# A change to a kernel

A Trainium2 kernel in raw Bass. Each change is traced through the code before it is run; then its result is given, and at the end why.

## The inputs

From the reference program:

~~~python
D_MODEL = 2048
BATCH = 1
SEQ = 256
DEPTH = 1
CHUNK = 64
EPS = 1e-6
SSM_EXPAND = 2
D_INNER = SSM_EXPAND * D_MODEL
SSM_HEAD_DIM = 64
SSM_HEADS = D_INNER // SSM_HEAD_DIM
SSM_GROUPS = 8
SSM_HPG = SSM_HEADS // SSM_GROUPS
SSM_STATE = 128
SSM_CONV = 4
CONV_DIM = D_INNER + 2 * SSM_GROUPS * SSM_STATE
ATTN_HEAD_DIM = 128
ATTN_Q_HEADS = 16
ATTN_KV_HEADS = 4
ATTN_QPK = ATTN_Q_HEADS // ATTN_KV_HEADS
ATTN_SCALE = ATTN_HEAD_DIM ** -0.5
IDX_HEADS = 16
IDX_HEAD_DIM = 64
IDX_SCALE = (IDX_HEAD_DIM ** -0.5) * (IDX_HEADS ** -0.5)
TOPK_MAX = 256
Q_BLOCK = 128
N_BRANCHES = 2
D_FF = 2 * D_MODEL
FFN_CONV = 3
IN_SPLITS = (D_INNER, CONV_DIM, SSM_HEADS,
             ATTN_Q_HEADS * ATTN_HEAD_DIM, ATTN_KV_HEADS * ATTN_HEAD_DIM, ATTN_KV_HEADS * ATTN_HEAD_DIM,
             IDX_HEADS * IDX_HEAD_DIM, IDX_HEAD_DIM, IDX_HEADS,
             N_BRANCHES * D_MODEL)
D_IN_PROJ = sum(IN_SPLITS)
kernel_name = "hybrid_ssd_dsa_gated_sandwich"
def setup_inputs(seed: int = 0) -> dict:
    key = jax.random.key(seed)
    ks = jax.random.split(key, 24)
    f32 = jnp.float32
    nrm = lambda k, shape, fan_in: jax.random.normal(k, shape, f32) * (fan_in ** -0.5)
    gain = lambda k: 1.0 + 0.02 * jax.random.normal(k, (DEPTH, D_MODEL), f32)
    dt0 = jnp.exp(jax.random.uniform(ks[9], (DEPTH, SSM_HEADS), f32) * (math.log(0.1) - math.log(0.001)) + math.log(0.001))
    dt_bias = dt0 + jnp.log(-jnp.expm1(-dt0))
    a_log = jnp.log(jax.random.uniform(ks[10], (DEPTH, SSM_HEADS), f32, 1.0, 16.0))
    return {
        "x": jax.random.normal(ks[0], (BATCH, SEQ, D_MODEL), f32),
        "norm_mix_pre": gain(ks[1]),
        "norm_mix_post": gain(ks[2]),
        "norm_ffn_pre": gain(ks[3]),
        "norm_ffn_post": gain(ks[4]),
        "w_in": nrm(ks[5], (DEPTH, D_MODEL, D_IN_PROJ), D_MODEL),
        "b_gate": 0.01 * jax.random.normal(ks[6], (DEPTH, N_BRANCHES * D_MODEL), f32),
        "conv_xbc_w": nrm(ks[7], (DEPTH, SSM_CONV, CONV_DIM), SSM_CONV),
        "conv_xbc_b": 0.01 * jax.random.normal(ks[8], (DEPTH, CONV_DIM), f32),
        "dt_bias": dt_bias,
        "a_log": a_log,
        "d_skip": 1.0 + 0.02 * jax.random.normal(ks[11], (DEPTH, SSM_HEADS), f32),
        "ssm_norm": 1.0 + 0.02 * jax.random.normal(ks[12], (DEPTH, D_INNER), f32),
        "w_ssm_out": nrm(ks[13], (DEPTH, D_INNER, D_MODEL), D_INNER),
        "w_attn_out": nrm(ks[14], (DEPTH, ATTN_Q_HEADS * ATTN_HEAD_DIM, D_MODEL), ATTN_Q_HEADS * ATTN_HEAD_DIM),
        "w_mix_out": nrm(ks[15], (DEPTH, D_MODEL, D_MODEL), D_MODEL),
        "w_up": nrm(ks[16], (DEPTH, D_MODEL, 2 * D_FF), D_MODEL),
        "conv_ffn_w": nrm(ks[17], (DEPTH, FFN_CONV, 2 * D_FF), FFN_CONV),
        "conv_ffn_b": 0.01 * jax.random.normal(ks[18], (DEPTH, 2 * D_FF), f32),
        "w_down": nrm(ks[19], (DEPTH, D_FF, D_MODEL), D_FF),
    }
def setup_inputs(seed=0):
    import zlib
    import numpy as np
    out = dict(_drawn_inputs(seed))
    spreads = {}
    factors = {'norm_mix_post': 3.354,
     'norm_ffn_pre': 3.55,
     'norm_ffn_post': 4.975,
     'b_gate': 8.0,
     'conv_xbc_b': 5.074,
     'd_skip': 5.215,
     'ssm_norm': 3.513,
     'conv_ffn_b': 7.095}
    for name, (base, spread) in spreads.items():
        noise = np.random.default_rng([zlib.crc32(name.encode()), seed]).standard_normal(out[name].shape)
        drawn = base * np.exp(spread * noise) if base else spread * noise
        out[name] = __import__('jax').numpy.asarray(drawn.astype(out[name].dtype))
    for name, factor in factors.items():
        out[name] = (out[name] * factor).astype(out[name].dtype)
    return out
~~~

## The kernel

This version passes the check below. Parts that the changes do not touch are left out, as marked.

~~~python
from contextlib import ExitStack
import concourse.bass as bass
from concourse import mybir
F32 = mybir.dt.float32
F32R = mybir.dt.float32r
BF16 = mybir.dt.bfloat16
ALU = mybir.AluOpType
ACT = mybir.ActivationFunctionType
AXIS = mybir.AxisListType
P = 128
T = 256
D = 2048
KT = D // P
# ... lines 14 to 45 left out
HALF, TILE = {}, {}
_h = _t = 0
for _name, _halves, _tiles in (("Q", 136, 32), ("S", 320, 80), ("G", 128, 16), ("O", 192, 16), ("M", 64, 8),
                               ("U", 256, 64), ("D", 128, 8)):
    HALF[_name], TILE[_name] = _h, _t
# ... lines 51 to 53 left out
V_HALVES, V_TILES = 16, 3
UNCOPIED = V_TILES + 32
IDX_BANK = (5, 6, 7, 4)
LEAD = 3
# ... lines 58 to 71 left out
WIDE = 512
V_WIDE = WIDE + IDXH
KD_BANK = 5
BY_T, LAST_SPLITS = 8, HALF["D"] + 64 - 4
H2_TURNS = [range(6)] + [(2 * j + 4, 2 * j + 5) for j in range(1, 6)] + [(), ()]
class Links:
# ... lines 78 to 85 left out
    def enter(self, i, first, per):
        self.start, self.per, self.shift = self.n, per, (i - first) * per
# ... lines 88 to 90 left out
def build(nc, x, norm_mix_pre, norm_mix_post, norm_ffn_pre, norm_ffn_post, w_in, b_gate, conv_xbc_w,
# ... lines 92 to 94 left out
    with ctx:
# ... lines 96 to 108 left out
        RH, RY, RO, RG = 0, 32 * K, 96 * K, 128 * K
# ... lines 110 to 120 left out
        stat, at = place("stat", [P, 3, 16], F32, at)
        mt_b, _ = place("mt_b", [P, 2, 3 * P], F32, at)
        both, _ = place("both", [P, 2, WIDE], F32, at)
# ... lines 124 to 133 left out
        h_s, _ = place("h_s", [P, KT, 2 * T], F32R, RH)
# ... lines 135 to 142 left out
        out_t, _ = place("out_t", [P, 2, D], F32, RO)
# ... lines 144 to 146 left out
        gate, _ = place("gate", [P, 2, 2 * D], F32, RG)
        gained, _ = place("gained", [P, 2, D], F32, RG)
        x2, _ = place("x2", [P, 2, D], F32, RG + 16 * K)
# ... lines 150 to 155 left out
        x_rows, at = place("x_rows", [P, 2, D], F32, RY + 32 * K)
        x_again, at = place("x_again", [P, 2, D], F32, RY)
        mix_gain, at = place("mix_gain", [P, D], F32, at)
        mix_junk, at = place("mix_junk", [P, WIDE], F32, at)
        diag2, _ = place("diag2", [P, 2, P], F32, at)
        ffn_gain, at = place("ffn_gain", [P, D], F32, RH + 16 * K)
# ... lines 162 to 204 left out
        bank = [ctx.enter_context(nc.psum_tensor(f"bank{b}", [P, 512], F32)) for b in range(8)]
# ... lines 206 to 208 left out
        hi_done, lo_done, half_used = sem("hi_done"), sem("lo_done"), sem("half_used")
        main_out, tile_out = sem("main_out"), sem("tile_out")
# ... lines 211 to 238 left out
        front_done, g_scaled, x2_pool, rb_mm, rb_out, u_scaled = (sem(n) for n in (
            "front_done", "g_scaled", "x2_pool", "rb_mm", "rb_out", "u_scaled"))
# ... lines 241 to 257 left out
        def _(sp):
# ... lines 259 to 309 left out
            with sp.Fori(0, QH // 2) as i:
                for m in range(4):
                    plain(win, m, i * 256 + Q0, i * 4 + (u + m), m)
            u = HALF["S"] // 2
            with sp.Fori(0, GROUPS) as i:
# ... lines 315 to 319 left out
            u = HALF["G"] // 2
            with sp.Fori(0, GROUPS) as i:
                for m in range(8):
                    wide(win, m, i * WIDE + GATE0, i * 8 + (u + m), m % 4)
            u = HALF["O"] // 2
            with sp.Fori(0, 4) as i:
# ... lines 326 to 329 left out
            u = HALF["M"] // 2
            with sp.Fori(0, 4) as i:
                for m in range(8):
                    wide(wmix, m, i * WIDE, i * 8 + (u + m), m % 4)
            u = HALF["U"] // 2
            with sp.Fori(0, 32) as i:
                for m in range(4):
                    two(wup, m, i, i * 4 + (u + m), m)
            u = HALF["D"] // 2
            with sp.Fori(0, 4) as i:
# ... lines 340 to 348 left out
        def _(pool):
# ... lines 350 to 355 left out
            pool.memset(stat[:, 0, 0:8], 0.0)
# ... lines 357 to 373 left out
            for name, a in rows.items():
                src = rows_of(a)
                r0, n = PAR[name], src.shape[0]
                for b in range(r0 // P, (r0 + n - 1) // P + 1):
                    lo, hi = max(r0, b * P), min(r0 + n, b * P + P)
                    pool.dma_start(par_rows[lo - b * P:hi - b * P, b, :], src[lo - r0:hi - r0, :]).then_inc(par_in, 16)
                    loads += 1
            assert loads == PAR_LOADS, loads
            pool.wait_ge(tile_out, V_TILES + 1)
# ... lines 383 to 411 left out
            pool.wait_ge(tile_out, 18)
            stage_attention(0)
            stage_ssd(0)
            with pool.Fori(1, GROUPS) as i:
# ... lines 416 to 424 left out
            with pool.Fori(0, GROUPS) as i:
                pool.wait_ge(tile_out, i * 2 + TILE["G"])
# ... lines 427 to 434 left out
            for n in range(4):
                s, rows = n // 2, slice(64 * (n % 2), 64 * (n % 2) + 64)
                pool.wait_ge(half_used, HALF["M"] - 16 + 6 * n)
                pool.dma_start(x_again[rows, s, :], x_view[rows, s, :]).then_inc(x_again_in, 16)
            pool.wait_ge(half_used, HALF["M"] + 6)
            pool.dma_start(mix_gain[:], norm_mix_post.rearrange("a d -> (a d)").partition_broadcast(P)).then_inc(gain_in[0], 16)
            pool.wait_ge(half_used, HALF["U"])
            pool.dma_start(ffn_gain[:], norm_ffn_post.rearrange("a d -> (a d)").partition_broadcast(P)).then_inc(gain_in[1], 16)
            pool.wait_ge(x_again_in, 64)
            pool.wait_ge(tile_out, TILE["M"] + 8)
            pool.wait_ge(inverted, 1)
            for n, (q, t) in enumerate(((1, 1), (3, 0), (3, 1))):
# ... lines 447 to 449 left out
                else:
                    link(pool.tensor_scalar(gained[:, t, at], gained[:, t, at], stat[:, 0, 12 + t:13 + t], None, ALU.mult))
                    linked()
                pool.tensor_tensor(x2[:, t, at], gained[:, t, at], x_again[:, t, at], ALU.add).then_inc(x2_pool, 1)
            pool.wait_ge(rb_out, 1)
            with pool.Fori(0, 16) as i:
                for k in range(2):
                    for t in range(2):
                        pool.wait_ge(tile_out, i * 4 + (TILE["U"] + 2 * k + t + 1))
# ... lines 459 to 461 left out
        def _(act):
# ... lines 463 to 467 left out
            def split(i, per, c):
                slot, m = (c // 2) % 4, c % 2
                first = isinstance(i, int) and isinstance(c, int) and i == 0 and c < 2
                if first and c == 0:
                    act.wait_ge(raw_first, 16)
                elif m == 0 or first:
                    act.wait_ge(raw_in[slot], i * (LOADS * 2 * per) + 16 * (LOADS * (c // 8 + 1) - (1 if slot == 0 else 0)))
                last = isinstance(i, int) and i == 1 and c >= LAST_SPLITS
                if not last and (not isinstance(i, int) or i * per + c >= 4):
                    act.wait_ge(half_used, i * per + (c - 3))
                if last:
                    act.activation(last_hi[:, c % 4, :], raw[:, slot, 2 * m:2 * m + 2, :].rearrange("p k c -> p (k c)"),
                                   ACT.Copy).then_inc(hi_done, 1)
                elif isinstance(i, int) and c < V_HALVES:
                    act.activation(v_hi[:, c % 4, 0:WIDE], raw[:, slot, 2 * m:2 * m + 2, :].rearrange("p k c -> p (k c)"), ACT.Copy)
                    if c % 4 == 0:
                        act.wait_ge(idx_in[c // 4], 16)
                    act.activation(v_hi[:, c % 4, WIDE:V_WIDE], idx_raw[:, c, :], ACT.Copy).then_inc(hi_done, 1)
                elif isinstance(i, int) and c < V_HALVES + 8:
                    act.activation(w_hi[:, c % 4, :, 0:P], raw[:, slot, 2 * m:2 * m + 2, 0:P], ACT.Copy).then_inc(hi_done, 1)
                else:
                    act.activation(w_hi[:, c % 4, :, :], raw[:, slot, 2 * m:2 * m + 2, :], ACT.Copy).then_inc(hi_done, 1)
            def main_copy(i, halves, tiles, h, n, b):
                act.wait_ge(half_used, i * halves + (h + 1))
                if not isinstance(i, int) or i * tiles + n >= 2:
                    act.wait_ge(tile_out, i * tiles + (n - 1))
                act.activation(tmp[:, n % 2, :], bank[b][:, 0:T], ACT.Copy).then_inc(main_out, 1)
# ... lines 495 to 503 left out
            for kt in range(4):
                h_hi_of(kt)
                if kt < 3:
                    split(0, 0, kt)
            def x_square(q):
# ... lines 509 to 513 left out
                act.activation(junk[:, 0, 0:WIDE], x_rows[:, 0, X_CHUNK * q:X_CHUNK * q + X_CHUNK], ACT.Square,
                               accum_out=stat[:, 0, 2 * q:2 * q + 1]).then_inc(x_sq, 1)
            def normed_hi_of(kt):
                act.wait_ge(normed, kt + 1)
                act.activation(h_s[:, kt, 0:T], yn[:, kt % 2, :], ACT.Copy).then_inc(normed_hi, 1)
            for j in range(V_HALVES):
                split(0, 0, j + LEAD)
# ... lines 521 to 524 left out
                if j == 13:
                    act.wait_ge(x_sums, 1)
                    act.activation(stat[:, 0, 14:16], stat[:, 0, 8:10], ACT.Sqrt, scale=1.0 / D,
                                   bias=eps[:, 0:1]).then_inc(x_rms, 1)
            for p in range(1, 8):
                for j in range(8):
                    split(0, 0, 8 * p + 8 + j + LEAD)
# ... lines 532 to 563 left out
            with act.Fori(0, 4) as i:
                for j in range(16):
                    split(i, 16, 72 + j + LEAD)
                    if j % 8 == 1:
                        act.wait_ge(normed, i * 2 + (8 + j // 8 + 1))
                        act.activation(h_s[:, bass.ds(i * 2 + (8 + j // 8), 1), 0:T].rearrange("p a t -> p (a t)"),
# ... lines 570 to 574 left out
            H, N = HALF["S"], TILE["S"]
            def attention_exp(i, a):
                act.wait_ge(lg_done, i * 2 + (a + 1))
                act.activation(prob[:, a, 0:P], prob[:, a, 0:P], ACT.Exp, bias=stats[:, a, 2:3], accum_out=stats[:, a, 4:5])
                act.activation(prob[:, a, P:3 * P], prob[:, a, P:3 * P], ACT.Exp, bias=stats[:, a, 3:4],
                               accum_out=stats[:, a, 5:6]).then_inc(exp_done, 1)
# ... lines 581 to 588 left out
            def first_tap(i, k, tile):
                for t in range(2):
                    act.wait_ge(tile_out, i * 10 + (N + 2 * k + t + 1))
# ... lines 592 to 597 left out
            def z_tanh(i, k):
                for t in range(2):
                    act.wait_ge(tile_out, i * 10 + (N + 2 * k + t + 1))
# ... lines 601 to 611 left out
            with act.Fori(0, GROUPS) as i:
                for j in range(40):
                    split(i, 40, H + j + LEAD)
# ... lines 615 to 646 left out
            H, N = HALF["G"], TILE["G"]
            with act.Fori(0, GROUPS) as i:
                for j in range(16):
                    split(i, 16, H + j + LEAD)
                    if j < 4:
# ... lines 652 to 655 left out
                        act.activation(sq[:, j % 2, :], tile_of(y_raw, i * 4 + j), ACT.Square).then_inc(sq_done, 1)
# ... lines 657 to 666 left out
                        act.activation(dst, yn[:, (j + 1) % 2, :], ACT.Copy).then_inc(yn_hi, 1)
            H, N = HALF["O"], TILE["O"]
            def merged_hi(c):
                for n in range(4):
                    kt = c * 4 + n
                    act.wait_ge(m_mm, c * 4 + (n + 1))
                    dst = h_s[:, kt, 0:T] if isinstance(c, int) else (
                        h_s[:, bass.ds(kt, 1), 0:T].rearrange("p a t -> p (a t)"))
                    act.activation(dst, bank[4 + n][:, 0:T], ACT.Copy, scale=0.5).then_inc(m_hi, 1)
            def branch_turn(i, before):
                for j in range(48):
                    split(i, 48, H + j + LEAD)
                    if before is not None and j == 7:
                        merged_hi(before)
                    if j in (2, 4, 6, 8):
                        t, b = (j // 2 - 1) % 2, (j - 2) // 4
                        at = gate[:, t, bass.ds(i * WIDE + D * b, WIDE)]
                        act.activation(at, at, ACT.Tanh, scale=0.5).then_inc(gate_tanh, 1)
            act.wait_ge(tile_out, N)
            branch_turn(0, None)
            with act.Fori(1, 4) as i:
                branch_turn(i, i - 1)
            H, N = HALF["M"], TILE["M"]
            def wide_sq(i, per, h, n, k, use, junk, roots=False):
                for t in range(2):
                    q = i * 4 + (2 * k + t)
                    if t == 0:
                        act.wait_ge(front_done, i * 2 + (2 * (use // 2) * 2 + k + 1))
                    else:
                        act.wait_ge(half_used, i * per + (h + 1))
                    act.wait_ge(main_out, i * 4 + (n - UNCOPIED + 2 * k + t))
                    dst = stat[:, use, q:q + 1] if isinstance(q, int) else stat[:, use, bass.ds(q, 1)]
                    act.activation(junk[:], bank[2 * k + t][:], ACT.Square, accum_out=dst).then_inc(main_out, 1)
                    if roots:
                        root_of(use, t)
            def root_of(use, t):
                act.wait_ge(summed, use + t + 1)
                act.activation(stat[:, use, 10 + t:11 + t], stat[:, use, 8 + t:9 + t], ACT.Sqrt, scale=1.0 / D,
                               bias=eps[:, 0:1]).then_inc(rooted, 1)
            def root(use):
                act.wait_ge(summed, use + 1)
                act.activation(stat[:, use, 10:12], stat[:, use, 8:10], ACT.Sqrt, scale=1.0 / D,
                               bias=eps[:, 0:1]).then_inc(rooted, 1)
# ... lines 710 to 729 stand in the diff
                q, t = (n // 2 + 1) % 4, n % 2
                if (q, t) in ((1, 1), (3, 0), (3, 1)):
                    act.wait_ge(x2_pool, 1 if q == 1 else 2 + t)
                else:
                    act.wait_ge(x2_done, (4 + t, 1, 2 + t)[q])
                if n:
                    act.wait_ge(x2_sq, n)
                act.activation(mix_junk[:], x2[:, t, WIDE * q:WIDE * q + WIDE], ACT.Square,
                               accum_out=stat[:, 1, 2 * q + t:2 * q + t + 1]).then_inc(x2_sq, 1)
            def h2_hi_of(kt):
                act.wait_ge(h2_mm, kt + 1)
                act.activation(o_s[:, kt, 0:T], bank[4 + kt % 4][:, 0:T], ACT.Copy,
                               scale=col("ffn_pre", kt)).then_inc(h2_hi, 1)
            H, N = HALF["U"], TILE["U"]
            def ffn_first(f, k):
                for t in range(2):
                    act.wait_ge(u_scaled, f * 2 + (t + 1))
                    act.activation(fcc[:, t, :], fpad[:, k, t, 2:2 + T], ACT.Identity,
                                   scale=col("ffn_w", f + (2 * 64 + 32 * t)), bias=col("ffn_b", f + 32 * t)).then_inc(f_first, 1)
            def ffn_gelu(f):
                act.wait_ge(f_taps, f * 2 + 1)
                act.activation(fg[:], fcc[:, 0, :], ACT.Gelu_apprx_tanh).then_inc(f_gelu, 1)
            def ffn_hi(f):
                act.wait_ge(f_act, f + 1)
                dst = y_s[:, f, 0:T] if isinstance(f, int) else y_s[:, bass.ds(f, 1), 0:T].rearrange("p a t -> p (a t)")
                act.activation(dst, fa[:], ACT.Copy).then_inc(f_hi, 1)
            def ffn_turn(i, turn):
                for k in range(2):
                    f = i * 2 + (k - 1)
                    for j in range(8):
                        if turn == 0 and k == 0:
                            for kt in H2_TURNS[j]:
                                h2_hi_of(kt)
                        split(i, 16, H + 8 * k + j + LEAD)
                        if turn == 0:
                            if 6 <= 8 * k + j < 14:
                                x2_square(8 * k + j - 6)
                            if (k, j) == (1, 6):
                                root(1)
                        elif turn == 1 and k == 0:
                            if j == 0:
                                act.wait_ge(rb_mm, 1)
                                act.activation(rstd[:], bank[4][:, 0:T], ACT.Copy).then_inc(rb_out, 1)
# ... lines 773 to 794 left out
            with act.Fori(2, 16) as i:
                ffn_turn(i, 2)
            H, N = HALF["D"], TILE["D"]
            def down_turn(i, last):
                for k in range(2):
                    for j in range(32):
                        if not last or 32 * k + j + LEAD < 64:
                            split(i, 64, H + 32 * k + j + LEAD)
# ... lines 803 to 810 left out
                    wide_sq(i, 64, H + 32 * k + 31, N, k, 2, ffn_junk, last and k == 1)
            with act.Fori(0, 1) as i:
# ... lines 813 to 815 left out
        def _(dve):
            links = Links(dve, dve_link)
            link, linked = links.link, links.linked
            def lo(i, per, c):
                dve.wait_ge(hi_done, i * per + (c + 1))
                of_raw = raw[:, (c // 2) % 4, 2 * (c % 2):2 * (c % 2) + 2, :]
                if isinstance(i, int) and i == 1 and c >= LAST_SPLITS:
                    dve.tensor_tensor(last_lo[:, c % 4, :], of_raw.rearrange("p k c -> p (k c)"),
                                      last_hi[:, c % 4, :].bitcast(F32), ALU.subtract).then_inc(lo_done, 1)
                elif isinstance(i, int) and c < V_HALVES:
                    dve.tensor_tensor(v_lo[:, c % 4, 0:WIDE], of_raw.rearrange("p k c -> p (k c)"),
                                      v_hi[:, c % 4, 0:WIDE].bitcast(F32), ALU.subtract)
                    dve.tensor_tensor(v_lo[:, c % 4, WIDE:V_WIDE], idx_raw[:, c, :], v_hi[:, c % 4, WIDE:V_WIDE].bitcast(F32),
                                      ALU.subtract).then_inc(lo_done, 1)
                elif isinstance(i, int) and c < V_HALVES + 8:
                    dve.tensor_tensor(w_lo[:, c % 4, :, 0:P], of_raw[:, :, 0:P], w_hi[:, c % 4, :, 0:P].bitcast(F32),
                                      ALU.subtract).then_inc(lo_done, 1)
                else:
                    dve.tensor_tensor(w_lo[:, c % 4, :, :], of_raw, w_hi[:, c % 4, :, :].bitcast(F32),
                                      ALU.subtract).then_inc(lo_done, 1)
            def evac(i, per, n, b, dst, skip=V_TILES):
                dve.wait_ge(main_out, i * per + (n - skip + 1))
                dve.tensor_tensor(dst, bank[b][:, T:2 * T], tmp[:, n % 2, :], ALU.add).then_inc(tile_out, 1)
# ... lines 839 to 842 left out
            def x_square(q):
# ... lines 844 to 849 left out
                link(dve.tensor_tensor_reduce(out=junk[:, 1, 0:WIDE], in0=at, in1=at, scale=1.0, scalar=0.0, op0=ALU.mult,
                                              op1=ALU.add, accum_out=stat[:, 0, 2 * q + 1:2 * q + 2]))
# ... lines 852 to 859 left out
            def normed_lo_of(kt, y):
                part = (lambda c: h_s[:, kt, c:c + T]) if isinstance(kt, int) else (
                    lambda c: h_s[:, bass.ds(kt, 1), c:c + T].rearrange("p a t -> p (a t)"))
                dve.wait_ge(normed_hi, kt + 1)
                dve.tensor_tensor(part(T), yn[:, y, :], part(0).bitcast(F32), ALU.subtract).then_inc(normed_split, 1)
            def evac_normed(i, per, n, b, dsts):
                marks = []
                for t in range(2):
                    dve.wait_ge(main_out, i * per + (n + t - V_TILES + 1))
                    marks.append(link(dve.tensor_tensor(dsts[t], bank[b + t][:, T:2 * T], tmp[:, (n + t) % 2, :], ALU.add)))
                for t in range(2):
                    linked(marks[t])
                    dve.tensor_tensor(dsts[t], dsts[t], rstd[:], ALU.mult).then_inc(tile_out, 1)
            dve.wait_ge(consts, 1)
            dve.wait_ge(mix_out, 1)
            for kt in range(4):
                h_lo_of(kt)
                if kt < 3:
                    lo(0, 0, kt)
# ... lines 879 to 898 left out
            for j in range(V_HALVES):
                lo(0, 0, j + LEAD)
# ... lines 901 to 904 left out
                if j == 12:
                    linked()
                    dve.wait_ge(x_sq, 4)
                    dve.tensor_reduce(stat[:, 0, 8:10], stat[:, 0, 0:8].rearrange("p (n t) -> p t n", t=2), AXIS.X,
                                      ALU.add).then_inc(x_sums, 1)
                if j == 14:
                    dve.wait_ge(x_rms, 1)
                    dve.reciprocal(stat[:, 0, 10:12], stat[:, 0, 14:16]).then_inc(x_inv, 1)
            dve.wait_ge(x_inv, 1)
            for t in range(2):
                dve.tensor_scalar(diag1[:, t, :], ident[:], stat[:, 0, 10 + t:11 + t], None, ALU.mult).then_inc(diag1_done, 1)
            dve.wait_ge(half_used, V_HALVES)
            for t in range(2):
                root = stat[:, 0, 10 + t:11 + t]
                for k in range(2):
                    ins = dve.tensor_scalar(v_tok[:, 2 * k:2 * k + 2, P * t:P * t + P],
                                            bank[2 * t + k][:, 0:T].rearrange("p (k d) -> p k d", k=2), root, None, ALU.mult)
                    if (t, k) == (1, 0):
                        ins.then_inc(tile_out, 1)
                dve.tensor_scalar(dw_tok[:, t, 64:64 + IDXH], bank[2 * t + 1][:, T:T + IDXH], root, root, ALU.mult,
                                  ALU.mult).then_inc(tile_out, 1)
            for p in range(1, 8):
                for j in range(8):
# ... lines 928 to 931 left out
                    lo(0, 0, 8 * p + 8 + j + LEAD)
# ... lines 933 to 973 left out
                if p == 1:
                    dve.wait_ge(main_out, 1)
                    link(dve.tensor_tensor(dt_w[:], bank[KD_BANK][:, T:2 * T], tmp[:, V_TILES % 2, :], ALU.add))
                    linked()
                    dve.tensor_tensor(dt_w[:], dt_w[:], rstd[:], ALU.mult).then_inc(tile_out, 1)
# ... lines 979 to 985 left out
            with dve.Fori(0, 4) as i:
                links.enter(i, 0, 14)
                for j in range(16):
# ... lines 989 to 993 left out
                    lo(i, 16, 72 + j + LEAD)
# ... lines 995 to 1011 left out
            H, N = HALF["S"], TILE["S"]
            def attention_logits(i, a):
                for n, (c0, c1) in enumerate(((0, P), (P, 3 * P))):
                    last = dve.tensor_tensor_reduce(out=prob[:, a, c0:c1], in0=of_head[a][:, c0:c1], in1=score[:, c0:c1],
                                                    scale=ATTN_SCALE, scalar=TAKEN, op0=ALU.add, op1=ALU.max,
                                                    accum_out=stats[:, a, n:n + 1])
# ... lines 1018 to 1090 left out
            with dve.Fori(0, GROUPS) as i:
                links.enter(i, 0, 16)
                for j in range(40):
                    if j == 2:
                        dve.wait_ge(misc_ready, i * MISC_S + (MISC_Q + 2))
                    lo(i, 40, H + j + LEAD)
# ... lines 1097 to 1138 left out
            H, N = HALF["G"], TILE["G"]
# ... lines 1140 to 1142 left out
            def gate_out(i, k):
                dve.wait_ge(half_used, i * 32 + (H + 16 * k + 16))
                dve.wait_ge(bias_in, i * 32 + (16 * k + 16))
                for t in range(2):
                    dve.tensor_tensor(gate[:, t, bass.ds(i * (2 * WIDE) + WIDE * k, WIDE)], bank[2 * k + t][:], gate_bias[:],
                                      ALU.add).then_inc(tile_out, 1)
            with dve.Fori(0, GROUPS // 2) as i:
                links.enter(i, 0, 2)
                for k in range(2):
                    for j in range(16):
                        lo(i, 32, H + 16 * k + j + LEAD)
# ... lines 1154 to 1172 left out
            H, N = HALF["O"], TILE["O"]
            def gated_branch(i, b):
                dve.wait_ge(half_used, i * 48 + (H + 32 + 16 * b))
                for t in range(2):
                    g = gate[:, t, bass.ds(i * WIDE + D * b, WIDE)]
                    dve.wait_ge(gate_tanh, i * 4 + (2 * b + t + 1))
                    dve.scalar_tensor_tensor(out=g, in0=g, scalar=1.0, in1=bank[2 * b + t][:], op0=ALU.add,
                                             op1=ALU.mult).then_inc(tile_out, 1)
            def merge(i):
                for t in range(2):
                    dve.wait_ge(tile_out, i * 4 + (N + 3 + t))
                    dve.tensor_tensor(both[:, t, :], gate[:, t, bass.ds(i * WIDE, WIDE)],
                                      gate[:, t, bass.ds(i * WIDE + D, WIDE)], ALU.add).then_inc(merged, 1)
            def merged_lo(c):
                for n in range(4):
                    kt = c * 4 + n
                    part = (lambda at: h_s[:, kt, at:at + T]) if isinstance(c, int) else (
                        lambda at: h_s[:, bass.ds(kt, 1), at:at + T].rearrange("p a t -> p (a t)"))
                    dve.wait_ge(m_hi, c * 4 + (n + 1))
                    dve.scalar_tensor_tensor(out=part(T), in0=bank[4 + n][:, 0:T], scalar=0.5, in1=part(0).bitcast(F32),
                                             op0=ALU.mult, op1=ALU.subtract).then_inc(m_split, 1)
            def branch_turn(i, before):
                for j in range(48):
                    lo(i, 48, H + j + LEAD)
                    if before is not None and j == 7:
                        merged_lo(before)
                    if j in (31, 47):
                        gated_branch(i, j // 47)
                merge(i)
            branch_turn(0, None)
            with dve.Fori(1, 4) as i:
                branch_turn(i, i - 1)
            H, N = HALF["M"], TILE["M"]
            def wide_gain(i, per, n, b, gain, k, between=None):
                for t in range(2):
                    if t and between is not None:
                        between()
                    dve.wait_ge(main_out, i * per + (n - UNCOPIED + t + 1))
                    at = i * (2 * WIDE) + WIDE * k
                    dve.tensor_tensor(gained[:, t, bass.ds(at, WIDE)], bank[b + t][:], gain[:, bass.ds(at, WIDE)],
                                      ALU.mult).then_inc(tile_out, 1)
            def total(use):
                dve.tensor_reduce(stat[:, use, 8:10], stat[:, use, 0:8].rearrange("p (n t) -> p t n", t=2), AXIS.X,
                                  ALU.add).then_inc(summed, 1)
            def total_of_squares(use, n):
                dve.wait_ge(main_out, n - UNCOPIED + 8)
                total(use)
            def inverse(use):
# ... lines 1221 to 1241 stand in the diff
            def diagonals(use, halves=2):
                for t in range(halves):
                    dve.tensor_scalar(diag2[:, t, :], ident[:], stat[:, use, 12 + t:13 + t], None,
# ... lines 1245 to 1250 stand in the diff
                                         in1=o_s[:, kt, 0:T].bitcast(F32), op0=ALU.mult, op1=ALU.subtract).then_inc(h2_split, 1)
            link(dve.memset(fpad[:, :, :, 0:2], 0.0))
            H, N = HALF["U"], TILE["U"]
            def ffn_conv(f, k):
                mark = [0, 0]
                for n in (1, 0):
                    for t in range(2):
                        if n:
                            dve.wait_ge(f_first, f * 2 + (t + 1))
                        else:
                            linked(mark[t])
                        ins = dve.scalar_tensor_tensor(out=fcc[:, t, :], in0=fpad[:, k, t, n:n + T],
                                                       scalar=col("ffn_w", f + (n * 64 + 32 * t)), in1=fcc[:, t, :],
                                                       op0=ALU.mult, op1=ALU.add)
                        if n:
                            mark[t] = link(ins)
                        else:
                            ins.then_inc(f_taps, 1)
            def ffn_product(f):
                dve.wait_ge(f_gelu, f + 1)
                dve.wait_ge(f_taps, f * 2 + 2)
                dve.tensor_tensor(fa[:], fg[:], fcc[:, 1, :], ALU.mult).then_inc(f_act, 1)
            def ffn_lo(f):
                part = (lambda c: y_s[:, f, c:c + T]) if isinstance(f, int) else (
                    lambda c: y_s[:, bass.ds(f, 1), c:c + T].rearrange("p a t -> p (a t)"))
                dve.wait_ge(f_hi, f + 1)
                dve.tensor_tensor(part(T), fa[:], part(0).bitcast(F32), ALU.subtract).then_inc(act_split, 1)
            def ffn_turn(i, turn):
                for k in range(2):
                    f = i * 2 + (k - 1)
                    for j in range(8):
                        if turn == 0 and k == 0:
                            for kt in H2_TURNS[j]:
                                h2_lo_of(kt)
                                if kt == 3:
                                    second_x(0, 2 * WIDE, 3 * WIDE)
                                if kt == 5:
                                    second_x(1, 2 * WIDE, 3 * WIDE)
                        if (turn, k, j) == (0, 1, 6):
                            dve.wait_ge(x2_sq, 8)
                            total(1)
                        lo(i, 16, H + 8 * k + j + LEAD)
                        if turn == 0:
# ... lines 1294 to 1317 left out
                    for t in range(2):
                        evac(i, 4, N + 2 * k + t, 2 * k + t, fpad[:, k, t, 2:2 + T], UNCOPIED)
            ffn_turn(0, 0)
            ffn_turn(1, 1)
            with dve.Fori(2, 16) as i:
# ... lines 1323 to 1325 left out
            H, N = HALF["D"], TILE["D"]
            def down_turn(i, last):
                for k in range(2):
                    for j in range(32):
                        if not last or 32 * k + j + LEAD < 64:
                            lo(i, 64, H + 32 * k + j + LEAD)
# ... lines 1332 to 1338 left out
                    if not last or k == 0:
                        wide_gain(i, 4, N + 2 * k, 2 * k, ffn_gain, k)
            dve.wait_ge(gain_in[1], 16)
            with dve.Fori(0, 1) as i:
                down_turn(i, False)
            down_turn(1, True)
            def total_of(t):
                dve.wait_ge(main_out, N - UNCOPIED + 7 + t)
                dve.tensor_reduce(stat[:, 2, 8 + t:9 + t], stat[:, 2, t:8:2], AXIS.X, ALU.add).then_inc(summed, 1)
            def last_gain(t):
                dve.tensor_tensor(gained[:, t, 3 * WIDE:D], bank[2 + t][:], ffn_gain[:, 3 * WIDE:D],
                                  ALU.mult).then_inc(tile_out, 1)
            def inverse_of(t):
                dve.wait_ge(rooted, 3 + t)
                dve.reciprocal(stat[:, 2, 12 + t:13 + t], stat[:, 2, 10 + t:11 + t]).then_inc(inverted, 1)
                dve.wait_ge(inverted, 3 + t)
            def output(t, q):
                at = slice(WIDE * q, WIDE * q + WIDE)
                if q == 3:
                    dve.wait_ge(tile_out, N + 7 + t)
                dve.scalar_tensor_tensor(out=out_t[:, t, at], in0=gained[:, t, at], scalar=stat[:, 2, 12 + t:13 + t],
# ... lines 1360 to 1362 left out
            dve.wait_ge(tile_out, N + 6)
# ... lines 1364 to 1372 left out
        def _(pe):
            def half_of_one(c, src, k0, b, start):
# ... lines 1375 to 1381 left out
                last.then_inc(half_used, 1)
# ... lines 1383 to 1387 left out
            def v_half(c):
# ... lines 1389 to 1392 left out
                last.then_inc(half_used, 1)
            def half(i, per, c, src, k0, b0, b1, start):
# ... lines 1395 to 1402 left out
                last.then_inc(half_used, 1)
# ... lines 1404 to 1413 left out
            def wide_halves_by_t(i, per, c, src, kt, b, n):
                for m in range(n):
                    pe.wait_ge(lo_done, i * per + (c + m + 1))
                    last = wide_part(c + m, src, kt + m, b, 0, c + m >= LAST_SPLITS)
                last.then_inc(front_done, 1)
                for m in range(n):
                    wide_part(c + m, src, kt + m, b, 1, c + m >= LAST_SPLITS).then_inc(half_used, 1)
            def wide_half(i, per, c, src, kt, b, front=None):
                pe.wait_ge(lo_done, i * per + (c + 1))
                for t in range(2):
                    last = wide_part(c, src, kt, b, t)
                    if t == 0 and kt == front:
                        last.then_inc(front_done, 1)
                last.then_inc(half_used, 1)
            def first_half():
# ... lines 1429 to 1438 left out
                last.then_inc(half_used, 1)
# ... lines 1440 to 1466 left out
            for p in range(1, 8):
                if p >= 2:
                    pe.wait_ge(tile_out, 2 * p - 2)
# ... lines 1470 to 1508 left out
            with pe.Fori(0, 4) as i:
                for k in range(2):
                    pe.wait_ge(tile_out, i * 4 + (16 + 2 * k - 2))
                    for j in range(8):
                        half(i, 16, 72 + 8 * k + j, o_s, 2 * j, 2 * k, 2 * k + 1, j == 0)
            H, N = HALF["S"], TILE["S"]
            def logits(i):
                pe.wait_ge(tile_out, i * 10 + N)
# ... lines 1517 to 1565 left out
            with pe.Fori(0, GROUPS) as i:
                for k in range(5):
                    pe.wait_ge(tile_out, i * 10 + (N + 2 * k - (2 if k < 2 else 3)))
                    for m in range(8):
                        j = 8 * k + m
                        half(i, 40, H + j, h_s, 2 * m, 2 * k % 5, (2 * k + 1) % 5, m == 0)
                        if j == BOTH_LOGITS:
                            logits(i)
                        if j == BOTH_PROBS:
                            probs_t(i)
                        if j == VALUES_CB:
                            values(i)
                            c_b(i)
                        if j == 22:
                            x_tok(i, 0)
                        if j in (30, 37):
                            for q in range(2):
                                y_of_heads(i, j // 37 * 2 + q)
                            if j == 30:
                                x_tok(i, 1)
            H, N = HALF["G"], TILE["G"]
            with pe.Fori(0, GROUPS // 2) as i:
                for k in range(2):
                    pe.wait_ge(tile_out, i * 4 + (N + 2 * k - 2))
                    for j in range(16):
                        wide_half(i, 32, H + 16 * k + j, h_s, j, 2 * k)
                        if j == 7:
                            pe.wait_ge(sum_split, i * 2 + (k + 1))
                            pe.wait_ge(misc_read, i * 2 + (MISC_Q + k))
                            mm(misc[:, 0:T], ones[:].bitcast(F32R), sum_hi[:])
                            mm(misc[:, 0:T], ones[:].bitcast(F32R), sum_lo[:], False).then_inc(misc_ready, 1)
            H, N = HALF["O"], TILE["O"]
            def merged_t(c):
                pe.wait_ge(merged, c * 2 + 2)
                for n in range(4):
                    for t in range(2):
                        last = pe.transpose(bank[4 + n][:, P * t:P * t + P], both[:, t, P * n:P * n + P], ident[:])
                    last.then_inc(m_mm, 1)
            def branch_turn(i, before):
                pe.wait_ge(tile_out, i * 4 + (N - 2))
                for j in range(32):
                    pe.wait_ge(y_split, j + 1)
                    wide_half(i, 48, H + j, y_s, j, 0)
                    if before is not None and j == 5:
                        merged_t(before)
                pe.wait_ge(tile_out, i * 4 + N)
                for j in range(16):
                    wide_half(i, 48, H + 32 + j, o_s, j, 2)
            branch_turn(0, None)
# ... lines 1615 to 1632 stand in the diff
                if kt in (4, 8):
                    pe.wait_ge(x2_done, {4: 1, 8: 3}[kt])
                if kt in (4, 12):
                    pe.wait_ge(x2_pool, {4: 1, 12: 3}[kt])
                for t in range(2):
                    last = pe.transpose(bank[4 + kt % 4][:, P * t:P * t + P], x2[:, t, P * kt:P * kt + P], ident[:])
                last.then_inc(h2_mm, 1)
            pe.wait_ge(x_again_in, 64)
            for kt in range(4):
                for t in range(2):
                    mm(bank[4 + kt][:, P * t:P * t + P], x_again[:, t, P * kt:P * kt + P], ident[:], t == 0)
            pe.wait_ge(tile_out, TILE["M"] + 6)
            pe.wait_ge(diag2_done, 2)
            for kt in range(4):
                for t in range(2):
                    last = mm(bank[4 + kt][:, P * t:P * t + P], gained[:, t, P * kt:P * kt + P], diag2[:, t, :], False)
                last.then_inc(h2_mm, 1)
            H, N = HALF["U"], TILE["U"]
            def first_up_half():
                def part(t, k, w, at, to, start):
                    return pe.matmul(bank[t][:, to:to + T], w[:, H % 4, k, P * t:P * t + P], o_s[:, k, at:at + T],
                                     start=start, stop=True, skip_group_check=True)
                pe.wait_ge(lo_done, H + 1)
                for k in range(2):
                    pe.wait_ge(h2_hi, k + 1)
                    for t in range(2):
                        part(t, k, w_hi, 0, 0, k == 0)
                        part(t, k, w_lo, 0, T, False)
                for k in range(2):
                    pe.wait_ge(h2_split, k + 1)
                    for t in range(2):
                        last = part(t, k, w_hi, T, T, False)
                last.then_inc(half_used, 1)
            def up_turn(i, first):
                for k in range(2):
                    pe.wait_ge(tile_out, i * 4 + (N + 2 * k - 2))
                    for j in range(8):
                        if first and k == 0 and j == 0:
                            first_up_half()
                        else:
                            if first and k == 0:
                                pe.wait_ge(h2_split, 2 * j + 2)
                            half(i, 16, H + 8 * k + j, o_s, 2 * j, 2 * k, 2 * k + 1, j == 0)
                        if first and k == 0 and j < 6:
# ... lines 1677 to 1683 left out
            with pe.Fori(1, 16) as i:
                up_turn(i, False)
            H, N = HALF["D"], TILE["D"]
            def down_turn(i, last):
                for k in range(2):
                    pe.wait_ge(tile_out, i * 4 + (N + 2 * k - 2))
# ... lines 1690 to 1693 left out
                    if last and k:
                        pe.wait_ge(act_split, 32)
                        wide_halves_by_t(i, 64, H + 32 * k + 32 - BY_T, y_s, 32 - BY_T, 2 * k, BY_T)
            with pe.Fori(0, 1) as i:
# ... lines 1698 to 1702 left out
def kernel(**inputs):
# ... lines 1704 to 1712 left out
    args.append(nc.dram_tensor("out", (1, T, D), F32, kind="ExternalOutput").ap())
# ... lines 1714 to 1716 left out
~~~

## The check

Each version is built for the chip and then run in the instruction-level simulator with its race detector on. The run must end, and the outputs must be finite and agree with the reference within bounds. A version can fail by a data race, a semaphore race, a deadlock, NaN or inf, wrong values, a read of memory that it has not written, or a refusal by the build. The simulator fills memory that was never written with NaN and refuses most reads of bytes that still belong to an earlier tile.

## Change 1, to the kernel above

~~~diff
--- before.py
+++ after.py
@@ -710,20 +710,33 @@
             def load_root():
                 act.activation(eps[:, 4:5], eps[:, 0:1], ACT.Sqrt)
             load_root()
-            def mix_turn(i, first):
+            def mix_turn(i):
                 for k in range(2):
                     for j in range(16):
+                        last = i == 1 and k == 1
+                        if last and j == 13:
+                            mix_sq(0)
                         split(i, 32, H + 16 * k + j + LEAD)
-                        if first and (k, j) == (0, 1):
+                        if i == 0 and (k, j) == (0, 1):
                             merged_hi(3)
-                    wide_sq(i, 32, H + 16 * k + 15, N, k, 0, mix_junk)
-            mix_turn(0, True)
-            with act.Fori(1, 2) as i:
-                mix_turn(i, False)
+                    if last:
+                        mix_sq(1)
+                    else:
+                        wide_sq(i, 32, H + 16 * k + 15, N, k, 0, mix_junk)
+            def mix_sq(t):
+                if t == 0:
+                    act.wait_ge(front_done, 4)
+                else:
+                    act.wait_ge(half_used, HALF["U"])
+                act.wait_ge(main_out, N - UNCOPIED + 6 + t)
+                act.activation(mix_junk[:], bank[2 + t][:], ACT.Square,
+                               accum_out=stat[:, 0, 6 + t:7 + t]).then_inc(main_out, 1)
+            mix_turn(0)
+            mix_turn(1)
             root(0)
             act.wait_ge(inverted, 1)
             act.activation(diag2[:, 1, :], ident[:], ACT.Copy, scale=stat[:, 0, 13:14]).then_inc(diag2_done, 1)
-            act.wait_ge(tile_out, N + 8)
+            act.wait_ge(tile_out, N + 6)
             act.activation(gained[:, 1, WIDE:2 * WIDE], gained[:, 1, WIDE:2 * WIDE], ACT.Copy,
                            scale=stat[:, 0, 13:14]).then_inc(g_scaled, 1)
             def x2_square(n):
@@ -1221,21 +1234,29 @@
                 dve.wait_ge(rooted, use + 1)
                 dve.reciprocal(stat[:, use, 12:14], stat[:, use, 10:12]).then_inc(inverted, 1)
                 dve.wait_ge(inverted, use + 1)
-            def mix_turn(i, first):
+            def mix_turn(i):
                 for k in range(2):
                     for j in range(16):
+                        last = i == 1 and k == 1
+                        if last and j == 13:
+                            mix_gain_of(0)
                         lo(i, 32, H + 16 * k + j + LEAD)
-                        if first and (k, j) == (0, 1):
+                        if i == 0 and (k, j) == (0, 1):
                             merged_lo(3)
-                    if first and k == 0:
+                    if i == 0 and k == 0:
                         dve.wait_ge(gain_in[0], 16)
-                    wide_gain(i, 4, N + 2 * k, 2 * k, mix_gain, k, None if first or k == 0 else lambda: total_of_squares(0, N))
-            mix_turn(0, True)
-            with dve.Fori(1, 2) as i:
-                mix_turn(i, False)
+                    if not last:
+                        wide_gain(i, 4, N + 2 * k, 2 * k, mix_gain, k)
+            def mix_gain_of(t):
+                dve.wait_ge(main_out, N - UNCOPIED + 7 + t)
+                dve.tensor_tensor(gained[:, t, 3 * WIDE:D], bank[2 + t][:], mix_gain[:, 3 * WIDE:D],
+                                  ALU.mult).then_inc(tile_out, 1)
+            mix_turn(0)
+            mix_turn(1)
+            total_of_squares(0, N)
             inverse(0)
             dve.wait_ge(x_again_in, 64)
-            dve.wait_ge(tile_out, N + 8)
+            dve.wait_ge(tile_out, N + 6)
             def second_x(t, c0, c1):
                 dve.scalar_tensor_tensor(out=x2[:, t, c0:c1], in0=gained[:, t, c0:c1], scalar=stat[:, 0, 12 + t:13 + t],
                                          in1=x_again[:, t, c0:c1], op0=ALU.mult, op1=ALU.add).then_inc(x2_done, 1)
@@ -1245,6 +1266,7 @@
                                       ALU.mult).then_inc(diag2_done, 1)
             diagonals(0, 1)
             second_x(0, WIDE, 2 * WIDE)
+            mix_gain_of(1)
             def h2_lo_of(kt):
                 dve.wait_ge(h2_hi, kt + 1)
                 dve.scalar_tensor_tensor(out=o_s[:, kt, T:2 * T], in0=bank[4 + kt % 4][:, 0:T], scalar=col("ffn_pre", kt),
@@ -1615,18 +1637,20 @@
             with pe.Fori(1, 4) as i:
                 branch_turn(i, i - 1)
             H, N = HALF["M"], TILE["M"]
-            def mix_turn(i, first):
+            def mix_turn(i):
                 for k in range(2):
                     pe.wait_ge(tile_out, i * 4 + (N + 2 * k - 2))
-                    for j in range(16):
-                        if first and k == 0:
+                    last = i == 1 and k == 1
+                    for j in range(12 if last else 16):
+                        if i == 0 and k == 0:
                             pe.wait_ge(m_split, j + 1)
                         wide_half(i, 32, H + 16 * k + j, h_s, j, 2 * k, 15)
-                        if first and (k, j) == (0, 2):
+                        if i == 0 and (k, j) == (0, 2):
                             merged_t(3)
-            mix_turn(0, True)
-            with pe.Fori(1, 2) as i:
-                mix_turn(i, False)
+                    if last:
+                        wide_halves_by_t(i, 32, H + 28, h_s, 12, 2, 4)
+            mix_turn(0)
+            mix_turn(1)
             def h2_bank(kt):
                 if kt >= 4:
                     pe.wait_ge(h2_split, kt - 3)
~~~

### Trace

1. Hunks in order.
 - ACT `mix_turn`: loop trip 1 becomes Python `i = 1`. The last square pair becomes `mix_sq(0)` at j = 13 and `mix_sq(1)` after the splits. These touch banks 2 and 3, `stat[:, 0, 6:8]`, `mix_junk`, `front_done`, `half_used` and `main_out`. The later `tile_out` wait drops from N+8 to N+6.
 - DVE `mix_turn`: the same unrolling. The last `wide_gain` becomes `mix_gain_of(0)` at j = 13 and `mix_gain_of(1)` after `second_x`. `total_of_squares` moves after the turn, and a `tile_out` wait becomes N+6.
 - PE `mix_turn`: the last quarter does 12 `wide_half` calls, then `wide_halves_by_t(i, 32, H + 28, h_s, 12, 2, 4)`.

2. Constants. The half counts give HALF M = 136+320+128+192 = 776, U = 840 and D = 1096. The tile counts give TILE M = 144 and U = 152. UNCOPIED is 35. Within M, `main_out` starts at 144-35 = 109.

3. Does a plain `i = 1` select a wrong branch in `split` or `lo`? The special case needs `i == 1 and c >= LAST_SPLITS`, and LAST_SPLITS = 1096+60 = 1156. The largest c here is 776+16+15+3 = 810. `c < V_HALVES + 8` is false too. The ordinary `w_hi`/`w_lo` branch is taken, and the counts use `i * per + c` as before. `bass.ds` with an int start already occurred in `mix_turn(0, True)`.

4. PE counts. In the last quarter, j = 0..11 are halves 32+776+16+j = 824..835. `wide_halves_by_t` waits `lo_done >= i * per + (c + m + 1)` = 32+804+m+1 = 837..840, which means halves 836..839. The weight slot index (c+m)%4 is 804%4 = 0, and 836%4 = 0 as well. The `h_s` rows are 12..15. The flag `c + m >= LAST_SPLITS` is 804.. >= 1156, false. The body of `wide_part` is left out; its call form is the one `down_turn` already uses.

5. Can the four-half block starve the split ring? Half 839 is split after `half_used >= c - 3`, that is 32+(807-3) = 836. Halves 0..835 are used by the 12 `wide_half` calls. So all four slots fill before any of the block's `half_used` increments is needed. On ACT, j = 12 splits c = 776+16+15 = 807, half 839, so it precedes `mix_sq(0)` at j = 13. On DVE, `lo` of half 839 is likewise at j = 12, before `mix_gain_of(0)`. PE therefore gets lo_done 840 without needing the new instructions. The cycle does not form.

6. `front_done`: `wide_half(..., 15)` increments it once in each of the first three quarters, and the block once, giving 4. `mix_sq(0)` waits 4, equal to the old i*2+k+1. The D phase expects 4 plus its own, so its base is unchanged. The increment is on the final t = 0 matmul. The Trainium skill's TensorE page says matmuls start and complete in program order, so bank 2 is finished. The block's remaining matmuls write bank 3 (`b` + t), so ACT's bank 2 read meets no TensorE write.

7. ACT squares. Six earlier squares bring `main_out` to 115. `mix_sq(0)` waits 109+6 = 115, `mix_sq(1)` waits 116. Each wait covers the previous `mix_junk` write. `mix_sq(1)` also waits `half_used >= 840`, so bank 3 is complete. Between them, the splits of halves 840..842 wait 837, 838 and 839, all supplied by the block's t = 1 part. Slot reuse is sound: the half 836 increment follows both its t = 0 and t = 1 matmuls. Columns 6 and 7 of `stat` match q = 4+2+t.

8. DVE at j = 13: `mix_gain_of(0)` waits main_out 109+7 = 116, met by `mix_sq(0)`, which ACT issues before its U splits. So bank 2 is never read by ACT and DVE together. Then `lo` of 840..842 follows ACT's splits. `total_of_squares(0, N)` waits 117, all eight accumulators. `root(0)` on ACT follows `mix_sq(1)` and waits `summed`; `inverse(0)` waits `rooted`. The chain is acyclic. `mix_gain_of(1)` waits 109+8 = 117, already met, so bank 3 is not shared with ACT either.

9. `tile_out` order. Six `wide_gain` writes give 145..150, `mix_gain_of(0)` gives 151, `mix_gain_of(1)` gives 152. Who reads `gained` under the reduced waits? ACT's in-place scale reads t = 1 columns 512..1023, written by (0, k=1, t=1), value 148, under the N+6 = 150 wait. `second_x(0, WIDE, 2 * WIDE)` needs 147; the later `second_x` of columns 1024..1535 need 149 and 150. All are covered. PE's `gained` products use columns 0..511 under `TILE["M"] + 6`.

10. Who reads columns 1536..2047, the delayed ones? In the printed lines, Pool's (3,0) and (3,1), after `pool.wait_ge(tile_out, TILE["M"] + 8)` = 152. That also covers the delayed write. Pool's `x2_pool`, which PE wants at kt = 4, comes after 152. DVE issues `mix_gain_of(1)` before any `h2_lo_of`, and its only wait is main_out 117, so no loop closes through PE.

11. Could U's matmuls overwrite banks 2 or 3 before the delayed gain? `up_turn` waits `i * 4 + (N + 2 * k - 2)`: with k = 0 that is 150, for banks 0 and 1, whose final readers are 149 and 150. With k = 1 it is 152, for banks 2 and 3. That wait covers the delayed read, and the ACT squares through main_out.

12. Names and closures: `mix_sq` and `mix_gain_of` are defined before `mix_turn(0)` runs. `N` is still TILE["M"] at `mix_gain_of(1)`, since `H, N = HALF["U"]` on DVE comes later. `mix_gain[:, 3 * WIDE:D]` equals the old start 1024+512. One PSUM tensor input per DVE operation stays legal. Pool's `ffn_gain` load over the `h_s` region waits `half_used` 840, which is the block's final increment, after every `h_s` read.

13. Weighing: the riskiest access is the postponed DVE read of bank 3 in `mix_gain_of(1)`, closed by the k = 1 wait of 152 in `up_turn` and Pool's wait of 152. The four-half block fits the four slots exactly. No fault was found in the printed lines; the unseen `wide_part` is the remaining uncertainty. The version is expected to pass.

Verdict before the run: it passes the check (chance of passing: 92 in 100).

### Result

The version passed the check.

## Why change 1 passed

A near version failed with a data race:

~~~text
PsumBankConflict: PSUM bank conflict (core 0): Activation READ(bank3) and the earlier DVE READ(bank3) both use PSUM bank 3, partitions 0-31, and nothing orders them: the earlier instruction is DVE instruction #1845 and engine Activation is only synchronized with DVE instructions through #1841.
Prior Instruction I-6801 : DVE TensorTensor wait:S[half_used]>=840 out=[dt.float32@gained_83_set+3584:[[4096, 128], [1, 512]]] in=[dt.float32@bank3_set:[[512, 128], [1, 512]], dt.float32@mix_gain_92_set+1536:[[2048, 128], [1, 512]]] op=AluOpType.mult  update:S[tile_out]++1
[cut]
~~~

From that version to this one (the hunks that bear on the fault; 3 others are left out):

~~~diff
--- before.py
+++ after.py
@@ -1242,22 +1239,15 @@
                     for j in range(16):
                         last = i == 1 and k == 1
-                        if last and j == 15:
-                            continue
+                        if last and j == 13:
+                            mix_gain_of(0)
                         lo(i, 32, H + 16 * k + j + LEAD)
-                        if last and j == 14:
-                            mix_gain_of(0)
                         if i == 0 and (k, j) == (0, 1):
                             merged_lo(3)
                     if i == 0 and k == 0:
                         dve.wait_ge(gain_in[0], 16)
-                    if last:
-                        mix_gain_of(1)
-                    else:
+                    if not last:
                         wide_gain(i, 4, N + 2 * k, 2 * k, mix_gain, k)
             def mix_gain_of(t):
-                if t == 0:
-                    dve.wait_ge(front_done, 4)
-                else:
-                    dve.wait_ge(half_used, HALF["U"])
+                dve.wait_ge(main_out, N - UNCOPIED + 7 + t)
                 dve.tensor_tensor(gained[:, t, 3 * WIDE:D], bank[2 + t][:], mix_gain[:, 3 * WIDE:D],
                                   ALU.mult).then_inc(tile_out, 1)
@@ -1277,5 +1267,5 @@
             diagonals(0, 1)
             second_x(0, WIDE, 2 * WIDE)
-            lo(1, 32, H + 31 + LEAD)
+            mix_gain_of(1)
             def h2_lo_of(kt):
                 dve.wait_ge(h2_hi, kt + 1)
~~~

The easiest place to break is the last pair of PSUM reads. ACT squares banks 2 and 3 (`mix_sq`) and DVE multiplies the same banks by the gain (`mix_gain_of`). The rule comes from the message and the Trainium skill's PSUM page: ACT and DVE may not access one bank and quadrant at once, read with read included.

In the near version `mix_gain_of(1)` waited `half_used >= HALF["U"]`, printed as `wait:S[half_used]>=840`. `mix_sq(1)`, as the passing version prints it and as no hunk shown here changes it, waits for that value too, then for `main_out` 116, which `mix_sq(0)` supplies. PE finishing bank 3 released both readers and nothing ordered them. The message names bank 3 and the DVE multiply I-6801. The Activation instruction is cut, so it is likely `mix_sq(1)`.

Here `dve.wait_ge(main_out, N - UNCOPIED + 7 + t)` gives 144-35+7 = 116 for t=0 and 117 for t=1. Those values are the increments of `mix_sq(0)` and `mix_sq(1)`, so ACT's read is finished first. The old `wide_gain` had the same 116 and 117.

The new place of `mix_gain_of(1)` guards it again. It follows `total_of_squares(0, N)`, whose wait is 109+8 = 117. Delaying it is safe because `up_turn` waits `tile_out` 152 before reusing banks 2 and 3.

Nothing here was run on a chip.

The trace in hindsight. The forecast was right. Step 8 decided it: `main_out` 116 and 117 put each DVE read after ACT's square of the same bank, the order the near version lacked for bank 3. Step 13 credits the bank 3 read to "the k = 1 wait of 152 in `up_turn` and Pool's wait of 152". Those protect against PE's overwrite and Pool's early read of `gained`; the near fault is closed by step 8's wait. Steps 4, 6 and 7 rested on the left-out `wide_part`, taken to write bank `b + t`. Step 10 rested partly on Pool's left-out lines. The pass leaves no checker complaint from either. The counts recomputed here (839 at j = 12, `front_done` 4, `tile_out` 145 to 152, `half_used` 837 to 839) hold. One sentence of step 5 is wrong as worded: the 12 `wide_half` calls use halves 824..835, as step 4 says, and not 0..835; its conclusion stands, since the last of them brings `half_used` to 836.

To carry over. When a change splits the square and the gain of one PSUM bank apart, check that the second reader's waits order it after the first reader, as a wait on the first reader's own increment does here, and not only after the matmul, because two engines' reads of one bank conflict too.
